# A change to a kernel

A Trainium2 kernel in raw Bass. Each change is traced through the code before it is run; then its result is given, and at the end why.

## The inputs

From the reference program:

~~~python
D_MODEL = 2048
BATCH = 1
SEQ = 256
DEPTH = 1
CHUNK = 64
N_META = 16
HEAD_DIM = 128
SB_HEADS = 8
FOX_HEADS = 8
SB_WIDTH = SB_HEADS * HEAD_DIM
FOX_WIDTH = FOX_HEADS * HEAD_DIM
MIX_WIDTH = SB_WIDTH + FOX_WIDTH
C_IN = 3 * SB_WIDTH + 4 * FOX_WIDTH + FOX_HEADS
Q_BLOCK = 128
PEER_HEADS = 8
PEER_TOPK = 16
N_KEYS = 128
N_EXPERTS = N_KEYS * N_KEYS
D_KEY = 256
PEER_BLOCK = 128
EPS = 1e-6
N_ATTN_HEADS = 8
ATTN_WIDTH = N_ATTN_HEADS * HEAD_DIM
MOBA_BLOCK = 256
MOBA_TOPK = 3
Q_CHUNK = 32
ROPE_THETA = 10000.0
SSM_WIDTH = D_MODEL // 2
SSM_GROUP = 16
SSM_GROUPS = SSM_WIDTH // SSM_GROUP
SSM_STATE = 64
FFN_HIDDEN = 5632
CONV_WIDTH = 3
N_BRANCHES = 2
N_MOD = 6
IN_WIDTH = 3 * ATTN_WIDTH + SSM_WIDTH + N_BRANCHES * D_MODEL
NEG_INF = -1e30
_drawn_inputs = setup_inputs
def setup_inputs(seed=0):
    out = dict(first_inputs(seed))
    for name, value in second_inputs(seed + 1).items():
        if name != "x":
            out[name + "_2"] = value
    return out
def setup_inputs(seed=0):
    import zlib
    import numpy as np
    out = dict(_drawn_inputs(seed))
    spreads = {}
    factors = {'fox_q_gain': 4.75,
     'fox_k_gain': 5.353,
     'sb_out_gain': 2.991,
     'fox_out_gain': 4.491,
     'norm_ffn': 2.714,
     'b_mod_2': 7.94,
     'norm1_g_2': 8.0,
     'q_norm_g_2': 8.0,
     'k_norm_g_2': 8.0,
     'ssm_lambda_re_2': 64.0,
     'ssm_lambda_im_2': 64.0,
     'ssm_log_dt_2': 64.0,
     'ssm_b_re_2': 64.0,
     'ssm_b_im_2': 64.0,
     'ssm_c_re_2': 64.0,
     'ssm_c_im_2': 64.0,
     'w_glu_2': 3.336,
     'b_glu_2': 196.793,
     'norm2_g_2': 8.0,
     'conv_b_2': 33.473}
    for name, (base, spread) in spreads.items():
        noise = np.random.default_rng([zlib.crc32(name.encode()), seed]).standard_normal(out[name].shape)
        drawn = base * np.exp(spread * noise) if base else spread * noise
        out[name] = __import__('jax').numpy.asarray(drawn.astype(out[name].dtype))
    for name, factor in factors.items():
        out[name] = (out[name] * factor).astype(out[name].dtype)
    return out
~~~

## The kernel

This version passes the check below. Parts that the changes do not touch are left out, as marked.

~~~python
from contextlib import ExitStack, contextmanager
import numpy as np
import concourse.bass as bass
from concourse import mybir
F32 = mybir.dt.float32
F32R = mybir.dt.float32r
BF16 = mybir.dt.bfloat16
I32 = mybir.dt.int32
U32 = mybir.dt.uint32
ALU = mybir.AluOpType
ACT = mybir.ActivationFunctionType
AX = mybir.AxisListType
P = 128
SEQ = 256
META = 16
KEYS = META + SEQ
D = 2048
KC = D // P
HEADS = 8
RING = 4
HALF = 1024
PAIRS = 2
# ... lines 23 to 26 left out
N_SUB = 128
# ... lines 28 to 31 left out
MOD_FIRST = 3
MOD_RING = 4
# ... lines 34 to 47 left out
FIRST = {}
_n = 0
for _name, _halves in STREAM:
    FIRST[_name] = _n
    _n += _halves
TOTAL = _n
SPLITS = {"h": 4, "merged": 8, "h2": 12, "h3": 16, "ys0": 17, "ya": 18, "ys": 20, "m2": 24, "h4": 28}
# ... lines 55 to 75 left out
def build(nc, d, out):
    ctx = ExitStack()
    with ctx:
# ... lines 79 to 93 left out
        sb_hi, sb_lo = parts("sb_parts", 8, 192)
# ... lines 95 to 103 left out
        whi = sb("whi", [P, PAIRS, HALF], F32R)
        wlo = sb("wlo", [P, PAIRS, HALF], F32R)
# ... lines 106 to 140 left out
        PS = ctx.enter_context(nc.psum_tensor("PS", [P, 8, 512], F32))
# ... lines 142 to 154 left out
        sq0 = region(0, KC, KEYS)
# ... lines 156 to 162 left out
        fox_y, sb_y = fox_q[:, :, META:], fox_k[:, :, META:]
# ... lines 164 to 179 left out
        fox_hi = split_view("fox_hi", at_big + 4 * 24304, 8, SEQ, SEQ)
        fox_lo = split_view("fox_lo", at_big + 4 * 26352, 8, SEQ, SEQ)
# ... lines 182 to 184 left out
        TAIL = 88
        qx = region(TAIL * SEQ, 16, SEQ)
        sx = region((TAIL + 16) * SEQ, 2, 16, N_SUB)
# ... lines 188 to 228 left out
        keysx = region((TAIL - 8) * SEQ, D)
        raw_in = [sem(f"raw_in{s}") for s in range(RING)]
        hi_ready = sem("hi_ready")
        lo_ready = sem("lo_ready")
        quarters_used = sem("quarters_used")
        in_f32, in_hi, in_ready = sem("in_f32"), sem("in_hi"), sem("in_ready")
        stage_hi, stage_lo = sem("stage_hi"), sem("stage_lo")
        x1_saved, x1_back, x0_again = sem("x1_saved"), sem("x1_back"), sem("x0_again")
        banks_free = sem("banks_free")
# ... lines 238 to 245 left out
        squares_mid, squares_pv, squares_end = (sem("squares_" + n) for n in "mid pv end".split())
        sums = sem("sums")
        added_mid, added_end = sem("added_mid"), sem("added_end")
        var_ready = sem("var_ready")
        rstd_ready = sem("rstd_ready")
        modw_in = [sem(f"modw_in{s}") for s in range(MOD_RING)]
        mod_added, gates_open = sem("mod_added"), sem("gates_open")
        modw_used = sem("modw_used")
# ... lines 254 to 265 left out
        sb_z, sb_soft, sb_vt, sb_v, sb_log, sb_after, sb_logw, sb_expw, sb_out, sb_free, sb_squared, sb_added, sb_summed = (
            sem("sb_" + n) for n in "z soft vt v log after logw expw out free squared added summed".split())
# ... lines 268 to 273 left out
        keys_in = sem("keys_in")
        sx_done = sem("sx_done")
        sx_copied = sem("sx_copied")
# ... lines 277 to 292 left out
        ask_high, ask_low = sem("ask_high"), sem("ask_low")
# ... lines 294 to 297 left out
        def _(sp):
# ... lines 299 to 302 left out
            for name, halves in STREAM:
                with sp.Fori(0, halves // RING) as g:
                    for s in range(RING):
                        sp.wait_ge(lo_ready, g * (2 * RING) + 2 * (FIRST[name] + s + 1))
                        sp.dma_start(raw[:, s, :], d[name][g * RING + s]).then_inc(raw_in[s], 16)
# ... lines 308 to 312 left out
        def _(pool):
# ... lines 314 to 331 left out
            with pool.Fori(0, MOD_EARLY) as part:
                for kc in range(KC):
                    pool.wait_ge(modw_used, part * KC + kc + 1)
                    pool.dma_start(modring[:, kc % MOD_RING, :],
                                   d["w_mod"][part * KC + kc]).then_inc(modw_in[kc % MOD_RING], 16)
# ... lines 337 to 347 left out
            pool.wait_ge(in_ready, SPLITS["h"] + 4)
# ... lines 349 to 353 left out
            def fetch_mid(kc):
                pool.wait_ge(modw_used, MOD_EARLY * KC + kc + 3)
                pool.dma_start(modring_mid[:, kc % 2, :], d["w_mod"][MOD_EARLY * KC + kc]).then_inc(modw_in[kc % MOD_RING], 16)
            fetch_mid(0)
            fetch_mid(1)
            for n in range(KC - 1):
                if n > 0:
                    pool.wait_ge(squares_mid, n + 1)
                    pool.wait_ge(added_mid, n - 1)
                    pool.tensor_tensor(sq0[:, 0, META:], sq0[:, 0, META:], sq0[:, n, META:], ALU.add).then_inc(added_mid, 1)
# ... lines 364 to 366 left out
            pool.dma_start(keysx[:, :], d["keys"]).then_inc(keys_in, 16)
# ... lines 368 to 397 left out
            for k in range(MOD_RING):
                pool.wait_ge(stage_lo, 46 + 2 * k)
                pool.dma_start(modring_late[:, k, :], d["w_mod"][MOD_FIRST * KC + k]).then_inc(modw_in[k], 16)
            for kc in range(MOD_RING, KC):
                pool.wait_ge(modw_used, MOD_FIRST * KC + kc + 1)
                pool.dma_start(modring_late[:, kc % MOD_RING, :],
                               d["w_mod"][MOD_FIRST * KC + kc]).then_inc(modw_in[kc % MOD_RING], 16)
            with pool.Fori(MOD_FIRST + 1, N_MOD) as part:
                for kc in range(KC):
                    pool.wait_ge(modw_used, part * KC + kc + 1)
                    pool.dma_start(modring_late[:, kc % MOD_RING, :],
                                   d["w_mod"][part * KC + kc]).then_inc(modw_in[kc % MOD_RING], 16)
# ... lines 410 to 428 left out
        def _(pe):
            CUT = 240
            def three(out, hi, lo, rhi, rlo, start, stop, cut=False, **more):
                pe.matmul(out, hi, rhi, start=start, stop=False, **more)
                if cut:
                    pe.matmul(out[:, 0:CUT], hi, rlo[:, 0:CUT], start=False, stop=False, **more)
                    pe.matmul(out[:, CUT:], hi, rlo[:, CUT:], start=False, stop=False, **more)
                else:
                    pe.matmul(out, hi, rlo, start=False, stop=False, **more)
                return pe.matmul(out, lo, rhi, start=False, stop=stop, **more)
# ... lines 439 to 445 left out
            def sum_squares(of, squared, added):
                pe.wait_ge(added, KC - 2)
                pe.matmul(PS[:, 7, 0:SEQ], ones[:, :], of[:, 0, :], start=True, stop=False)
                pe.wait_ge(squared, KC)
                pe.matmul(PS[:, 7, 0:SEQ], ones[:, :], of[:, KC - 1, :], start=False, stop=True).then_inc(sums, 1)
# ... lines 451 to 464 left out
            def dense_turn(name, chunk0, width, g, after=None, inputs=None, halves=None, shift=0, tiles=None, cuts=()):
                h0_ = FIRST[name]
                if True:
                    for c in range(4):
                        pe.wait_ge(banks_free, g * 4 + (chunk0 + c + 1))
                        for half in range(2):
                            for kc in range(8):
                                if kc % 4 == 0:
                                    pe.wait_ge(lo_ready, g * 16 + 2 * (RING + h0_ + 2 * c + half) + kc // 4 + 1)
                                    if inputs is not None and c == 0:
                                        pe.wait_ge(in_ready, inputs + 2 * half + kc // 4 + 1)
                                if tiles is not None and c == 0 and (half + kc == 0 or half * 8 + kc >= 12):
                                    pe.wait_ge(tiles, max(half * 8 + kc + 1, 12))
                                at_ = slice(kc * P, (kc + 1) * P)
                                hi, lo = tuple(t[:, half * 8:, :] for t in ((tok_hi, tok_lo) if name == "peer_u" else (up_hi, up_lo))) if halves is None else halves[half]
                                last = three(PS[:, (c + shift) % 4, 0:width], whi[:, half, at_], wlo[:, half, at_], hi[:, kc, :], lo[:, kc, :],
                                             half == 0 and kc == 0, half == 1 and kc == 7, c in cuts and half == 0 and kc == 3)
                                if kc % 4 == 3:
                                    last.then_inc(quarters_used, 1)
                        if after is not None:
                            after(c)
            def dense_step(name, chunk0, c, inputs=None, width=SEQ, cut=False):
                h0_ = FIRST[name]
                hi, lo = (t[:, :, KEYS - width:] for t in (hhi, hlo)) if name == "w_in" else (in_hi_, in_lo_)
                pe.wait_ge(banks_free, 4 + chunk0 + c - 1)
                for half in range(2):
                    for kc in range(8):
                        if kc % 4 == 0:
                            pe.wait_ge(lo_ready, 2 * (RING + h0_ + 2 * c + half) + kc // 4 + 1)
                            if inputs is not None:
                                pe.wait_ge(in_ready, inputs + 2 * half + kc // 4 + 1)
                        at_ = slice(kc * P, (kc + 1) * P)
# ... lines 497 to 501 left out
            def dense_half(name, chunk0, hi, lo, cuts=()):
                h0_ = FIRST[name]
                with pe.Fori(0, dict(STREAM)[name] // 8) as g:
                    for c in range(8):
                        pe.wait_ge(banks_free, g * 8 + (chunk0 + c + 1))
                        for kc in range(8):
                            if kc % 4 == 0:
                                pe.wait_ge(lo_ready, g * 16 + 2 * (RING + h0_ + c) + kc // 4 + 1)
                            at_ = slice(kc * P, (kc + 1) * P)
# ... lines 511 to 514 left out
            def spread(name, turns, staged):
                h0_ = FIRST[name]
                def body(g, opening, cut):
                    for b in range(4):
                        pe.wait_ge(stage_lo, g * 4 + (staged + b + 1))
                        for half in range(2):
                            if opening and b == 0 and half == 1:
                                pe.wait_ge(banks_free, 4 + 336 + 2 * FC)
                            for m in range(8):
                                if m % 4 == 0:
                                    pe.wait_ge(lo_ready, g * 16 + 2 * (RING + h0_ + 2 * b + half) + m // 4 + 1)
                                mm = half * 8 + m
                                at_ = slice(m * P, (m + 1) * P)
# ... lines 528 to 538 left out
            def spread_tokens(name, turns, staged, cuts):
                h0_ = FIRST[name]
                def body(g, opening, cut=False):
                    for b in range(4):
# ... lines 543 to 545 left out
                        for half in range(2):
                            if opens:
                                pe.wait_ge(banks_free, 4 + 88 + N_SUB - 2 + 2 * half)
                            for q in range(2):
                                pe.wait_ge(lo_ready, g * 16 + 2 * (RING + h0_ + 2 * b + half) + q + 1)
                                for t in range(2):
                                    o_ = slice(t * P, (t + 1) * P)
                                    for side in range(2):
                                        bank = PS[:, t * 4 + half * 2 + q, side * SEQ:(side + 1) * SEQ]
                                        at_ = slice((2 * q + side) * SEQ, (2 * q + side + 1) * SEQ)
# ... lines 556 to 584 left out
            def keep_warm(n, bank):
                for _ in range(n):
                    pe.matmul(PS[:, bank, 0:P], ones[:, :], ones[:, :], start=True, stop=True)
# ... lines 588 to 665 left out
            def beside_in(c):
                if c == 2:
                    pe.wait_ge(in_f32, 4)
# ... lines 669 to 704 left out
                    if c == b:
                        sb_scores(h)
                    if c == b + 1:
                        sb_later(h)
                        sb_values_turned(h)
                    if c == b + 5 and h == HEADS - 1:
                        sb_square_sum()
            def narrow(c):
                return c < 8 or c >= 48 or (c >= 24 and c % 3 == 0)
            for c in range(56):
# ... lines 715 to 732 stand in the diff
                if n == 0:
# ... lines 734 to 759 stand in the diff
            mod_turn(2, 7)
            dense("peer_u", 88, SEQ, (17, 18), cuts=(1,))
            dense("peer_u", 88, SEQ, (18, N_SUB // 4))
            spread_tokens("peer_v", N_SUB // 4, 0, (2, 10, 15, 17, 22, 26))
            for q in range(4):
                pe.wait_ge(acc_copied_a, q + 1)
                pe.wait_ge(acc_copied_v, q + 1)
                for c in range(4 * q, 4 * q + 4):
                    for t in range(2):
                        last = pe.transpose(PS[:, (c // 2 % 2) * 4 + q, (c % 2) * SEQ + t * P:(c % 2) * SEQ + (t + 1) * P],
# ... lines 770 to 778 left out
            pe.wait_ge(modw_used, N_MOD * KC + MOD_RING)
            pe.wait_ge(rstd_ready, 3)
            mod_sum_rows(modlate.rearrange("p a b -> p (a b)"), MOD_FIRST * KC, 7)
            keep_warm(8, 5)
# ... lines 783 to 865 left out
            pe.wait_ge(in_ready, SPLITS["ys0"])
            dense_half("w_glu", 280, ysh, ysl, cuts=(1,))
            pe.wait_ge(in_ready, SPLITS["ya"])
            dense_half("w_attn_br", 288, at_hi, at_lo, cuts=(1,))
            pe.wait_ge(in_ready, SPLITS["ys"])
# ... lines 871 to 874 left out
            def early_chunk(g, c):
                pe.wait_ge(banks_free, 336 + 4 * g + c + (3 if g == 0 and c < 2 else 1))
                for kc in range(KC):
                    half = kc // 8
                    if kc % 4 == 0:
                        pe.wait_ge(lo_ready, 2 * (RING + FIRST["w_up"] + 8 * g + 2 * c + half) + kc // 4 % 2 + 1)
                    if g == 0 and c == 0 and (kc == 0 or kc >= 12):
                        pe.wait_ge(early_lo, max(kc + 2, 13))
                    at_ = slice(kc % 8 * P, (kc % 8 + 1) * P)
# ... lines 884 to 896 left out
        def _(sc):
            s = Steps(sc, act_steps)
            f = sc.activation
            def split(g, first, n):
                for k in range(2):
                    m = first + n + k
                    sc.wait_ge(raw_in[m % RING], g * 32 + 16 * (m // RING + 1))
                    for q in range(2):
                        sc.wait_ge(quarters_used, g * 16 + (2 * m + q + 1))
                        f(whi[:, m % PAIRS, quarter(q)], raw[:, m % RING, quarter(q)], ACT.Copy).then_inc(hi_ready, 1)
# ... lines 907 to 927 left out
            def split_input(n, src, base, group, o, shift=None):
                for k in range(src.shape[1] // group):
                    sc.wait_ge(in_f32, n + k + 1)
                    if shift is not None:
                        for c in range(base + k * group, base + (k + 1) * group):
                            i = f(in_hi_[:, c, :], src[:, c - base, :], ACT.Identity, bias=shift(c))
                        i.then_inc(in_hi, 1)
                        continue
                    f((hhi if o == 0 else at_hi)[:, base + k * group:base + (k + 1) * group, :], src[:, k * group:(k + 1) * group, :],
                      ACT.Copy).then_inc(in_hi, 1)
# ... lines 938 to 966 left out
            for g in range(4):
                sc.wait_ge(x_in[g], 16)
                f(sq0[:, 4 * g:4 * g + 4, :], x0[:, 4 * g:4 * g + 4, :], ACT.Square).then_inc(squares, 1)
            for m in range(2):
                sc.wait_ge(raw_in[m], 16)
                sc.wait_ge(quarters_used, 2 * m + 2)
                f(whi[:, m, :], raw[:, m, :], ACT.Copy).then_inc(hi_ready, 2)
# ... lines 974 to 977 left out
            def split_quarter(m, q):
                if q == 0:
                    sc.wait_ge(raw_in[m % RING], 16 * (m // RING + 1))
                sc.wait_ge(quarters_used, 2 * m + q + 1)
                f(whi[:, m % PAIRS, quarter(q)], raw[:, m % RING, quarter(q)], ACT.Copy).then_inc(hi_ready, 1)
            def split_half(m):
                for q in range(2):
                    split_quarter(m, q)
            def beside_in(c):
# ... lines 987 to 1002 left out
                if c == 34:
                    sc.wait_ge(modw_used, MOD_EARLY * KC + MOD_RING)
                    sc.dma_start(xT[:, :, :], d["x"]).then_inc(x0_again, 16)
                for h in range(HEADS):
# ... lines 1007 to 1023 left out
                    if c == a + 5:
# ... lines 1025 to 1027 left out
                        f(fox_sq if h else fox_sum, fox_y[:, h, :], ACT.Square).then_inc(fa_squared, 1)
# ... lines 1029 to 1041 left out
                    if c == b + 5:
# ... lines 1043 to 1045 left out
                        f(sb_sq if h else sb_sum, sb_y[:, h, :], ACT.Square).then_inc(sb_squared, 1)
                if c == 49:
                    sc.wait_ge(mvar, 1)
                    f(rstd[:, 0, 0:SEQ], rstd[:, 0, 0:SEQ], ACT.Sqrt).then_inc(mrstd, 1)
                if c == 53:
                    sc.wait_ge(in_f32, SPLITS["h"] + 1)
                    f(fox_hi[:, 0:4, :], fox_y[:, 0:4, :], ACT.Copy).then_inc(in_hi, 1)
                    sc.wait_ge(mvar, 2)
                    f(rstd[:, 1, 0:SEQ], rstd[:, 1, 0:SEQ], ACT.Sqrt).then_inc(mrstd, 1)
            for c in range(56):
                beside_in(c)
                if c < 55:
# ... lines 1058 to 1067 stand in the diff
                    f(fox_q[:, n, META:], PS[:, c % 2, 0:SEQ], ACT.Copy)
                    f(sq16[:, n, META:], PS[:, c % 2, 0:SEQ], ACT.Square).then_inc(banks_free, 1)
                elif c < 16:
                    f(fox_k[:, n, :], PS[:, c % 2, 0:KEYS], ACT.Copy)
                    f(sq16[:, 8 + n, :], PS[:, c % 2, 0:KEYS], ACT.Square).then_inc(banks_free, 1)
                elif c < 24:
                    f(fox_v[:, n, :], PS[:, c % 2, 0:KEYS], ACT.Copy).then_inc(banks_free, 1)
                elif c >= 48:
                    f(gate1[:, n, META:], PS[:, c % 2, 0:SEQ], ACT.Sigmoid).then_inc(banks_free, 1)
                elif c % 3 == 0:
                    f(sb_q[:, h % 2, :], PS[:, c % 2, 0:SEQ], ACT.Copy, scale=SCALE).then_inc(banks_free, 1)
                elif c % 3 == 1:
# ... lines 1080 to 1088 stand in the diff
                f(ask_hi[:, c, :], xT[:, c, META:], ACT.Copy, scale=vecs[:, V_FFN + c:V_FFN + c + 1]).then_inc(ask_high, 1)
                f(sq0[:, c, META:], xT[:, c, META:], ACT.Square).then_inc(squares_mid, 1)
            sc.dma_start(d["x1"], xT[:, :, META:]).then_inc(x1_saved, 16)
# ... lines 1092 to 1097 stand in the diff
                if c == 1:
                    root(2)
# ... lines 1100 to 1110 stand in the diff
                f(ga[:, g * 4 + (start + k), :], PS[:, k, 0:SEQ], ACT.Gelu).then_inc(banks_free, 1)
            def gelu_out(start, turns):
                with sc.Fori(0, turns) as g:
# ... lines 1114 to 1121 stand in the diff
                if more:
# ... lines 1123 to 1131 stand in the diff
            sc.wait_ge(gates_added, 16 * TOPK * 2 * HEADS)
            sc.wait_ge(gated, 1)
            f(ev_first[0][:, :], ga[:, 112, :], ACT.Copy).then_inc(stage_hi, 1)
            gelu_out(124, 1)
            def state_steps(g):
                if g == 4:
                    sc.wait_ge(x1_saved, 16)
                    sc.dma_start(convw, d["convw"]).then_inc(lam_in, 16)
                    sc.dma_start(posi, d["pos"]).then_inc(lam_in, 16)
                    sc.dma_start(lamp[:, 0:3, :], d["lam"]).then_inc(lam_in, 16)
                if g == 5:
# ... lines 1143 to 1150 left out
            sc.wait_ge(modw_used, N_MOD * KC + MOD_RING)
# ... lines 1152 to 1158 left out
            split_input(SPLITS["h2"], h2b, 0, 4, META, lambda c: mod[:, c:c + 1])
# ... lines 1160 to 1186 left out
            def beside_in_2(c):
                if c == 1:
                    sc.wait_ge(in_ready, SPLITS["h3"])
# ... lines 1190 to 1196 left out
                if c == 58:
                    f(ysh[:, :, :], p2[:, 24:32, :], ACT.Copy).then_inc(in_hi, 1)
# ... lines 1199 to 1244 left out
            for k in range(16):
# ... lines 1246 to 1250 left out
                if k in (4, 5):
                    part = slice(4 * (k - 4), 4 * (k - 4) + 4)
                    sc.wait_ge(in_f32, SPLITS["ya"] + k - 3)
                    f(ya_hi[:, part, :], p2[:, 24 + 4 * (k - 4):28 + 4 * (k - 4), :], ACT.Copy).then_inc(in_hi, 1)
            def merged_high(q):
                sc.wait_ge(in_f32, SPLITS["ys"] + q + 1)
                to = mg_hi[:, 4 * q:4 * q + 4, :] if q < 2 else mhi[:, 4 * q - 8:4 * q - 4, :]
                f(to, h2b[:, 4 * q:4 * q + 4, :], ACT.Copy).then_inc(in_hi, 1)
# ... lines 1259 to 1323 left out
        def _(dv):
# ... lines 1325 to 1330 left out
            def split(g, first, n):
                for k in range(2):
                    m = first + n + k
                    for q in range(2):
                        dv.wait_ge(hi_ready, g * 16 + (2 * m + q + 1))
                        dv.tensor_tensor(wlo[:, m % PAIRS, quarter(q)], raw[:, m % RING, quarter(q)],
                                         whi[:, m % PAIRS, quarter(q)], ALU.subtract).then_inc(lo_ready, 1)
# ... lines 1338 to 1341 left out
            def split_input(n, src, base, group, o):
                for k in range(src.shape[1] // group):
                    dv.wait_ge(in_hi, n + k + 1)
                    where = slice(base + k * group, base + (k + 1) * group)
                    dv.tensor_tensor(at_lo[:, where, :], src[:, k * group:(k + 1) * group, :], at_hi[:, where, :],
                                     ALU.subtract).then_inc(in_ready, 1)
            def spread_in(name, turns, of, staged, last, lead=0, of_lead=None, beside=None):
                thi, tlo = (ev_hi, ev_lo) if name == "peer_v" else (dn_hi, dn_lo)
                def body(g, end, of, to=None, beside=None):
                    for k in range(4):
                        if not (end and k == 3):
                            dv.wait_ge(stage_hi, g * 4 + (staged + k + 2))
                            dv.tensor_tensor(tlo[:, (k + 1) % 2, :],
                                             to if to is not None and k == 3 else of(g * 4 + (k + 1)), thi[:, (k + 1) % 2, :],
                                             ALU.subtract).then_inc(stage_lo, 1)
# ... lines 1357 to 1371 left out
            def normalise(turn, width, x, h, group0, gain, shift=None, bank=7):
# ... lines 1373 to 1376 left out
                def first_split(k):
                    m, q = k // 2, k % 2
                    dv.wait_ge(hi_ready, 2 * m + q + 1)
                    dv.tensor_tensor(wlo[:, m, quarter(q)], raw[:, m, quarter(q)], whi[:, m, quarter(q)],
                                     ALU.subtract).then_inc(lo_ready, 1)
# ... lines 1382 to 1384 left out
                def low(k):
                    dv.wait_ge(in_hi, group0 + k + 1)
                    if shift is None:
                        dv.tensor_tensor(hlo[:, 4 * k:4 * k + 4, o:], h[:, 4 * k:4 * k + 4, :], hhi[:, 4 * k:4 * k + 4, o:],
                                         ALU.subtract).then_inc(in_ready, 1)
# ... lines 1390 to 1392 left out
                    i.then_inc(in_ready, 1)
                for k in range(4):
                    for c in range(4 * k, 4 * k + 4):
                        i = dv.scalar_tensor_tensor(h[:, c, :], x[:, c, :], gain(c), rstd[:, 0, 0:width], ALU.mult, ALU.mult)
                    i.then_inc(in_f32, 1)
# ... lines 1398 to 1406 left out
            def head_low_part(turn, width):
                dv.wait_ge(head_rstd, turn + 1)
                dv.tensor_tensor(root_lo[:, 0:width], rstd[:, 0, 0:width], root_hi[:, 0:width], ALU.subtract).then_inc(head_low, 1)
# ... lines 1410 to 1421 left out
            dv.memset(small[:, 26:27], 0.0).then_inc(lo_ready, 2 * RING)
            dv.memset(gmod[:, 15:16], 0.0).then_inc(quarters_used, 2 * PAIRS)
            dv.memset(small[:, 27:28], 0.0).then_inc(banks_free, 4)
            dv.memset(small[:, 28:29], 0.0).then_inc(modw_used, MOD_RING)
# ... lines 1426 to 1446 left out
            def accumulate(part, kc, acc, row):
                dv.wait_ge(modw_in[kc % MOD_RING], part * (KC // MOD_RING * 16) + (kc // MOD_RING + 1) * 16)
                dv.wait_ge(modw_used, part * KC + (kc + MOD_RING))
# ... lines 1450 to 1453 left out
                i.then_inc(modw_used, 1)
            def split_quarter(m, q):
                dv.wait_ge(hi_ready, 2 * m + q + 1)
                dv.tensor_tensor(wlo[:, m % PAIRS, quarter(q)], raw[:, m % RING, quarter(q)],
                                 whi[:, m % PAIRS, quarter(q)], ALU.subtract).then_inc(lo_ready, 1)
            def split_half(m):
                for q in range(2):
                    split_quarter(m, q)
# ... lines 1462 to 1494 left out
            def beside_in(c):
                if c < MOD_EARLY * KC:
                    part, kc = divmod(c, KC)
                    accumulate(part, kc, modacc[:, part, :], modring[:, kc % MOD_RING, :])
# ... lines 1499 to 1507 left out
                if c == 7:
                    dv.wait_ge(flog_ln, 1)
                    link(dv.scalar_tensor_tensor(logf, logf, 0.0, logt, ALU.min, ALU.subtract))
# ... lines 1511 to 1528 left out
                for h in range(HEADS):
                    f, b = FOX_AT + 3 * h, SB_AT + 3 * h
                    if c == f + 4:
                        dv.wait_ge(fa_out, h + 1)
                        move(fox_y[:, h, :], PS[:, 4, 0:SEQ]).then_inc(fa_free, 1)
# ... lines 1534 to 1537 left out
                    if c == b + 4:
                        dv.wait_ge(sb_out, h + 1)
                        move(sb_y[:, h, :], PS[:, 7, 0:SEQ]).then_inc(sb_free, 1)
# ... lines 1541 to 1547 left out
                if c in (50, 51):
                    dv.wait_ge(mrstd, 1)
                    for n in range(4 * (c - 50), 4 * (c - 50) + 4):
                        i = dv.scalar_tensor_tensor(fox_y[:, n, :], fox_y[:, n, :], vec(V_FOXG + n), rstd[:, 0, 0:SEQ], ALU.mult, ALU.mult)
                    link(i)
                if c == 52:
                    dv.wait_ge(banks_free, 4 + 52)
                    dv.tensor_tensor(fox_y[:, 0:4, :], fox_y[:, 0:4, :], gate1[:, 0:4, META:], ALU.mult).then_inc(in_f32, 1)
# ... lines 1556 to 1558 left out
                if c in (54, 55):
                    if c == 54:
                        dv.wait_ge(in_hi, SPLITS["h"] + 1)
                        dv.tensor_tensor(fox_lo[:, 0:4, :], fox_y[:, 0:4, :], fox_hi[:, 0:4, :], ALU.subtract).then_inc(in_ready, 1)
                    dv.wait_ge(mrstd, 2)
                    for n in range(4 * (c - 54), 4 * (c - 54) + 4):
                        i = dv.scalar_tensor_tensor(sb_y[:, n, :], sb_y[:, n, :], vec(V_SBG + n), rstd[:, 1, 0:SEQ], ALU.mult, ALU.mult)
                    if c == 55:
                        i.then_inc(in_f32, 1)
                        dv.wait_ge(banks_free, 4 + 55)
                        dv.tensor_tensor(fox_y[:, 4:7, :], fox_y[:, 4:7, :], gate1[:, 4:7, META:], ALU.mult).then_inc(in_f32, 1)
            for c in range(56):
                beside_in(c)
                if c < 55:
# ... lines 1573 to 1586 stand in the diff
                dv.scalar_tensor_tensor(ask_lo[:, c, :], xT[:, c, META:], vec(V_FFN + c), ask_hi[:, c, :],
                                        ALU.mult, ALU.subtract).then_inc(ask_low, 1)
            for c in range(KC):
                if c == 2:
                    keep_mod_rows(1, 6)
                split_half(FIRST["w_out"] + 2 * c + 2)
                if c > 0:
                    ask_low_tile(c - 1)
                split_half(FIRST["w_out"] + 2 * c + 3)
                dv.wait_ge(quarters_used, 2 * (PAIRS + FIRST["w_out"] + 2 * (c + 1)))
                dv.tensor_tensor(xT[:, c, META:], xT[:, c, META:], PS[:, (c + 2) % 4, 0:SEQ], ALU.add).then_inc(banks_free, 1)
                if c in MID_ADDED:
                    kc = MID_ADDED.index(c)
# ... lines 1600 to 1602 left out
            def low_tiles(k):
                dv.wait_ge(in_hi, SPLITS["merged"] + k + 1)
                tiles = slice(4 * k, 4 * k + 4)
                dv.tensor_tensor(tok_lo[:, tiles, :], hm[:, tiles, :], tok_hi[:, tiles, :], ALU.subtract).then_inc(in_ready, 1)
            def plain_tiles(k):
                for c in range(4 * k, 4 * k + 4):
                    i = dv.scalar_tensor_tensor(hm[:, c, :], xT[:, c, META:], vec(V_FFN + c), rstd[:, 0, 0:SEQ], ALU.mult, ALU.mult)
                i.then_inc(in_f32, 1)
            for c in range(KC):
                split_half(FIRST["w_query"] + 2 * c + 2)
                if c == 1:
                    dv.wait_ge(sums, 2)
                    link(dv.tensor_scalar(rstd[:, 1, 0:SEQ], PS[:, 7, 0:SEQ], 1.0 / D, EPS, ALU.mult, ALU.add))
                    dv.reciprocal(rstd[:, 0, 0:SEQ], rstd[:, 1, 0:SEQ]).then_inc(var_ready, 1)
                split_half(FIRST["w_query"] + 2 * c + 3)
# ... lines 1618 to 1621 left out
                if c in (3, 4, 7, 10):
                    plain_tiles((3, 4, 7, 10).index(c))
                if c in (5, 8, 11, 13):
                    low_tiles((5, 8, 11, 13).index(c))
                if c in (0, 2, 6, 9, 12, 14):
                    kc = len(MID_ADDED) + (0, 2, 6, 9, 12, 14).index(c)
                    accumulate(MOD_EARLY, kc, modmid[:, :], modring_mid[:, kc % 2, :])
                for n in (() if c == 0 else (0, 1) if c == 1 else (c,)):
                    dv.wait_ge(quarters_used, 2 * (PAIRS + FIRST["w_query"] + 2 * (n + 1)))
                    dv.tensor_tensor(qx[:, n, :], PS[:, n % 4, 0:SEQ], rstd[:, 0, 0:SEQ], ALU.mult).then_inc(banks_free, 1)
            v1, v2, vb = (small_t[:, k, :] for k in range(3))
            def low(u, n):
                m, q = FIRST["peer_u"] + 2 + n // 2, n % 2
                dv.wait_ge(hi_ready, u * 16 + (2 * m + q + 1))
                dv.tensor_tensor(wlo[:, m % PAIRS, quarter(q)], raw[:, m % RING, quarter(q)],
                                 whi[:, m % PAIRS, quarter(q)], ALU.subtract).then_inc(lo_ready, 1)
            def route_turn(u, half):
# ... lines 1639 to 1708 left out
            dv.tensor_tensor(ev_first[1][:, :], ga[:, 112, :], ev_first[0][:, :], ALU.subtract).then_inc(stage_lo, 1)
# ... lines 1710 to 1715 left out
            def beside_values(g, k):
# ... lines 1717 to 1747 left out
                if 14 <= g < 30 and k < 3:
# ... lines 1749 to 1751 left out
                    dv.wait_ge(modw_in[kc % MOD_RING], part * (KC // MOD_RING * 16) + (kc // MOD_RING + 1) * 16)
                    dv.wait_ge(modw_used, part * KC + kc + MOD_RING)
# ... lines 1754 to 1757 left out
                    i.then_inc(modw_used, 1)
# ... lines 1759 to 1787 left out
            def turns_left(n):
                sin, cos = s5_sin[n % 2], s5_cos[n % 2]
                dv.wait_ge(s5_raw, n + 1)
                dv.scalar_tensor_tensor(sin, cos, -ROUND, sin, ALU.add, ALU.subtract).then_inc(s5_angr, 1)
# ... lines 1792 to 1873 left out
            def beside_in_2(c):
# ... lines 1875 to 1888 left out
                if c == 8:
                    dv.wait_ge(mod_summed, 3)
                    add_mod(MOD_FIRST * KC, (N_MOD - MOD_FIRST) * KC, 7).then_inc(mod_added, 1)
# ... lines 1892 to 1911 left out
                if c == 59:
                    dv.wait_ge(in_hi, SPLITS["h3"] + 1)
                    dv.tensor_tensor(ysl[:, :, :], p2[:, 24:32, :], ysh[:, :, :], ALU.subtract).then_inc(in_ready, 1)
# ... lines 1915 to 1923 left out
            dv.memset(small[:, 26:27], 0.0).then_inc(in_f32, 2)
# ... lines 1925 to 1927 left out
            for k in range(16):
                if k % 2 == 0:
                    split(0, FIRST["w_attn_br"], k + 2)
                if k in (1, 2):
                    part = slice(24 + 4 * (k - 1), 28 + 4 * (k - 1))
                    dv.wait_ge(banks_free, 4 + 288)
                    dv.tensor_tensor(p2[:, part, :], p2[:, part, :], glug[:, 4 * (k - 1):4 * k, :], ALU.mult).then_inc(in_f32, 1)
                if k in (6, 7):
                    part = slice(4 * (k - 6), 4 * (k - 6) + 4)
                    dv.wait_ge(in_hi, SPLITS["ya"] + k - 5)
                    dv.tensor_tensor(ya_lo[:, part, :], p2[:, 24 + 4 * (k - 6):28 + 4 * (k - 6), :], ya_hi[:, part, :],
                                     ALU.subtract).then_inc(in_ready, 1)
# ... lines 1940 to 1943 left out
            def merged_low(q):
                hi, lo = (t[:, 4 * q:4 * q + 4, :] if q < 2 else m[:, 4 * q - 8:4 * q - 4, :]
                          for t, m in ((mg_hi, mhi), (mg_lo, mlo)))
                dv.wait_ge(in_hi, SPLITS["ys"] + q + 1)
                dv.tensor_tensor(lo, h2b[:, 4 * q:4 * q + 4, :], hi, ALU.subtract).then_inc(in_ready, 1)
            for k in range(16):
# ... lines 1950 to 1957 left out
                if k % 4 == 3:
                    i.then_inc(in_f32, 1)
                    dv.wait_ge(in_f32, SPLITS["ys"] + k // 4 + 1)
# ... lines 1961 to 1968 left out
            dv.tensor_tensor(early[:, 1, :, SEQ:SEQ + 2], mod[:, 48:64].unsqueeze(2).to_broadcast([P, KC, 2]),
                             early[:, 0, :, SEQ:SEQ + 2], ALU.subtract).then_inc(early_lo, 1)
            def early_low(c):
                dv.wait_ge(early_hi, c + 2)
                dv.scalar_tensor_tensor(early[:, 1, c, 0:SEQ], x2[:, c, :], gmod[:, c:c + 1], early[:, 0, c, 0:SEQ],
                                        ALU.mult, ALU.subtract).then_inc(early_lo, 1)
# ... lines 1975 to 2001 left out
            def low_part(t):
# ... lines 2003 to 2005 left out
                if t % 4 == 3:
                    i.then_inc(in_ready, 1)
            for c in range(EARLY + 4):
                split_quarter(FIRST["w_up"] + 2 * c + 2, 0)
                split_quarter(FIRST["w_up"] + 2 * c + 2, 1)
                if c == 1:
                    dv.wait_ge(sums, 4)
                    link(dv.tensor_scalar(rstd[:, 1, 0:SEQ], PS[:, 7, 0:SEQ], 1.0 / D, EPS, ALU.mult, ALU.add))
# ... lines 2014 to 2020 left out
                split_quarter(FIRST["w_up"] + 2 * c + 3, 0)
                for t in tiles_at(c - 1):
                    low_part(t)
                split_quarter(FIRST["w_up"] + 2 * c + 3, 1)
# ... lines 2025 to 2031 left out
            def up_turn(g, end=False):
                for k in range(4):
                    if end and k == 3:
                        dv.wait_ge(stage_hi, N_SUB + 1)
                        dv.tensor_tensor(dn_lo[:, 0, :], act[:, 0, :], dn_hi[:, 0, :], ALU.subtract).then_inc(stage_lo, 1)
# ... lines 2037 to 2058 left out
def kernel(x, meta_tokens, norm_mix, w_in, b_forget, fox_q_gain, fox_k_gain, sb_out_gain, fox_out_gain, w_out,
           norm_ffn, peer_w_query, peer_sub_keys, peer_u, peer_v, c_2, positions_2, w_mod_2, b_mod_2, norm1_g_2,
# ... lines 2061 to 2065 left out
    def columns(v):
        return np.asarray(v).reshape(-1, P).T
    def chunks(w):
        w = np.asarray(w).reshape(w.shape[0] // HALF, 8, P, w.shape[-1] // P, P)
        return w.transpose(3, 0, 2, 1, 4).reshape(-1, P, HALF)
    def rows_of(w):
        return w.reshape(-1, P, 2, HALF).transpose(0, 2, 1, 3).reshape(-1, P, HALF)
    a = {}
    rows = np.concatenate([np.asarray(meta_tokens), np.asarray(x)[0]], axis=0)
    a["x"] = rows.reshape(KEYS, KC, P).transpose(2, 1, 0)
    half = P // 2
    freq = (np.float32(10000.0) ** (-np.arange(half, dtype=np.float32) / np.float32(half))).astype(np.float32)
    bf = np.zeros((P, 1), np.float32)
    bf[:HEADS, 0] = np.asarray(b_forget)[0]
    vecs = [columns(v) for v in (norm_mix, sb_out_gain, fox_out_gain, fox_q_gain, fox_k_gain, norm_ffn, norm1_g_2,
                                 q_norm_g_2, k_norm_g_2, ssm_d_2, b_glu_2, norm2_g_2, b_mod_2, c_2)]
    vecs += [np.concatenate([freq, freq])[:, None], bf, np.zeros((P, 26), np.float32)]
    a["vecs"] = np.concatenate(vecs, axis=1)
    taps = np.concatenate([np.asarray(conv_w_2)[0], np.asarray(conv_b_2)], axis=0)
    a["convw"] = taps.reshape(4, 2, FC, P).transpose(3, 0, 2, 1).reshape(P, 4, 2 * FC)
    w_all = np.asarray(w_in)[0]
# ... lines 2087 to 2093 stand in the diff
    a["peer_u"] = a["peer_u"].reshape(N_SUB, N_SUB, 2, 8, P).transpose(1, 2, 4, 3, 0).reshape(-1, P, HALF)
    a["peer_v"] = np.asarray(peer_v)[0].reshape(N_SUB, N_SUB, D).transpose(1, 0, 2)
    a["peer_v"] = rows_of(np.roll(a["peer_v"], 16, axis=0))
    a["w_mod"] = np.asarray(w_mod_2)[0].reshape(KC, P, N_MOD, D).transpose(2, 0, 1, 3).reshape(N_MOD * KC, P, D)
    order = list(range(24, 32)) + list(range(24)) + list(range(32, 64))
    a["w_in_2"] = chunks(np.asarray(w_in_2)[0].reshape(D, 64, P)[:, order].reshape(D, 64 * P))
    a["w_glu"] = chunks(np.asarray(w_glu_2)[0])
    a["w_attn_br"] = chunks(np.asarray(w_attn_br_2)[0])
    a["w_ssm_br"] = chunks(np.asarray(w_ssm_br_2)[0])
    a["w_out_2"] = chunks(np.asarray(w_out_2)[0])
    up = chunks(np.asarray(w_up_2)[0]).reshape(2, FC, 2, P, HALF)
    a["w_up"] = up.transpose(1, 0, 2, 3, 4).reshape(-1, P, HALF)
    a["w_down"] = rows_of(np.asarray(w_down_2)[0])
    a["pos"] = np.broadcast_to(np.asarray(positions_2)[0], (P, SEQ))
    lam = [np.asarray(v)[0].reshape(32, P).T for v in (ssm_lambda_re_2, ssm_lambda_im_2)]
    lam.append(np.repeat(np.asarray(ssm_log_dt_2)[0].reshape(32, 2), half, axis=1).T)
    a["lam"] = np.stack(lam, axis=1)
    s5_b = np.zeros((8, 4, 2, 16, 2, 2, half), np.float32)
    s5_c = np.zeros((8, 2, half, 2, 4, 2, 16), np.float32)
    for part, (b, c) in enumerate(((ssm_b_re_2, ssm_c_re_2), (ssm_b_im_2, ssm_c_im_2))):
        b = np.asarray(b)[0].reshape(8, 4, 2, half, 16)
        c = np.asarray(c)[0].reshape(8, 4, 2, 16, half)
# ... lines 2116 to 2118 left out
    a["s5_b"] = s5_b.reshape(8, P, 2, P)
    a["s5_c"] = s5_c.reshape(8, P, 2, 4, 32).transpose(1, 2, 0, 3, 4).reshape(P, 2, 32, 32)
    nc = bacc.Bacc("TRN2", target_bir_lowering=False, num_devices=1)
    drams = {}
    for name in INPUTS:
        a[name] = np.ascontiguousarray(a[name])
# ... lines 2125 to 2132 left out
    return r.results[0]["y_dram"].transpose(2, 1, 0).reshape(1, SEQ, D)
~~~

## The check

Each version is built for the chip and then run in the instruction-level simulator with its race detector on. The run must end, and the outputs must be finite and agree with the reference within bounds. A version can fail by a data race, a semaphore race, a deadlock, NaN or inf, wrong values, a read of memory that it has not written, or a refusal by the build. The simulator fills memory that was never written with NaN and refuses most reads of bytes that still belong to an earlier tile.

## Change 1, to the kernel above

~~~diff
--- before.py
+++ after.py
@@ -715,18 +715,19 @@
                 dense_step("w_in", 0, c, 0 if c == 0 else None, SEQ if narrow(c) else KEYS)
                 beside_in(c)
             pe.wait_ge(modw_used, MOD_EARLY * KC + MOD_RING)
-            keep_warm(10, 6)
+            mixed = [(fox_hi, fox_lo, k) for k in range(4)] + [(sb_hi, sb_lo, k) for k in range(8)]
+            mixed += [(fox_hi, fox_lo, k) for k in range(4, 8)]
             for n in range(KC):
                 pe.wait_ge(banks_free, 56 + n + 1)
                 for half in range(2):
-                    hi, lo = (fox_hi, fox_lo) if half == 0 else (sb_hi, sb_lo)
                     for kc in range(8):
+                        hi, lo, tile = mixed[8 * half + kc]
                         if kc % 4 == 0:
                             pe.wait_ge(lo_ready, 2 * (RING + FIRST["w_out"] + 2 * n + half) + kc // 4 + 1)
                             if n == 0:
                                 pe.wait_ge(in_ready, SPLITS["h"] + 2 * half + kc // 4 + 1)
                         at_ = slice(kc * P, (kc + 1) * P)
-                        last = three(PS[:, (n + 2) % 4, 0:SEQ], whi[:, half, at_], wlo[:, half, at_], hi[:, kc, :], lo[:, kc, :],
+                        last = three(PS[:, (n + 2) % 4, 0:SEQ], whi[:, half, at_], wlo[:, half, at_], hi[:, tile, :], lo[:, tile, :],
                                      half == 0 and kc == 0, half == 1 and kc == 7, n in (1, 4) and half == 0 and kc == 3)
                         if kc % 4 == 3:
                             last.then_inc(quarters_used, 1)
@@ -734,26 +735,32 @@
                     mod_sum_rows(modacc.rearrange("p a b -> p (a b)"), MOD_EARLY * KC, 6)
                 if n == 3:
                     mod_turn(1, 6)
-            def squares_after(c):
-                if c == 0:
-                    sum_squares(sq0[:, :, META:], squares_mid, added_mid)
+            def key_scores(q4):
+                pe.wait_ge(banks_free, 4 + 72 + 4 * q4 + 4)
+                pe.wait_ge(keys_in, 16)
+                if q4 >= 2:
+                    pe.wait_ge(sx_copied, 4 * q4 - 6 if q4 == 2 else 6)
+                for t in range(2):
+                    for k in range(4):
+                        hp = q4 * 4 + k
+                        last = pe.matmul(PS[:, (6 if q4 == 1 else 4) + t, k * P:(k + 1) * P], qx[:, hp, t * P:(t + 1) * P],
+                                         keysx[:, hp * P:(hp + 1) * P], start=True, stop=True)
+                    last.then_inc(sx_done, 1)
+            def beside_query(g):
+                def after(c):
+                    if g == 0 and c == 0:
+                        sum_squares(sq0[:, :, META:], squares_mid, added_mid)
+                    if (g, c) in ((1, 2), (2, 2), (3, 2)):
+                        key_scores(g - 1)
+                return after
             asked = ((ask_hi[:, 0:8, :], ask_lo[:, 0:8, :]), (ask_hi[:, 8:, :], ask_lo[:, 8:, :]))
-            dense_turn("w_query", 72, SEQ, 0, squares_after, None, asked, tiles=ask_low, cuts=(1,))
+            dense_turn("w_query", 72, SEQ, 0, beside_query(0), None, asked, tiles=ask_low, cuts=(1,))
             for g in range(1, 4):
-                dense_turn("w_query", 72, SEQ, g, None, None, asked)
-            pe.wait_ge(banks_free, 4 + 88)
-            pe.wait_ge(keys_in, 16)
-            for n in range(8):
-                t, q4 = n // 4, n % 4
-                for k in range(4):
-                    hp = q4 * 4 + k
-                    last = pe.matmul(PS[:, n, k * P:(k + 1) * P], qx[:, hp, t * P:(t + 1) * P],
-                                     keysx[:, hp * P:(hp + 1) * P], start=True, stop=True)
-                last.then_inc(sx_done, 1)
-            pe.wait_ge(sx_copied, 8)
-            pe.wait_ge(modw_used, MOD_FIRST * KC + MOD_RING)
+                dense_turn("w_query", 72, SEQ, g, beside_query(g), None, asked)
             def mod_after(k):
                 if k == 0:
+                    key_scores(3)
+                    pe.wait_ge(modw_used, MOD_FIRST * KC + MOD_RING)
                     mod_sum_rows(modmid, KC, 7)
             dense_turn("peer_u", 88, SEQ, 0, mod_after, SPLITS["merged"], cuts=(1,))
             dense("peer_u", 88, SEQ, (1, 17), cuts=(1,))
@@ -1058,10 +1065,10 @@
                     split(0, FIRST["w_in"], 2 * c + 2)
                 else:
                     split_half(112)
-                    sc.wait_ge(in_f32, SPLITS["h"] + 3)
-                    f(fox_hi[:, 4:7, :], fox_y[:, 4:7, :], ACT.Copy).then_inc(in_hi, 1)
+                    sc.wait_ge(in_f32, SPLITS["h"] + 2)
                     sc.wait_ge(quarters_used, 2 * (PAIRS + 2 * 55 + 1))
-                    f(sb_hi, sb_y, ACT.Copy).then_inc(in_hi, 1)
+                    f(sb_hi[:, 0:4, :], sb_y[:, 0:4, :], ACT.Copy).then_inc(in_hi, 1)
+                    f(sb_hi[:, 4:8, :], sb_y[:, 4:8, :], ACT.Copy).then_inc(in_hi, 1)
                 sc.wait_ge(quarters_used, 2 * (PAIRS + 2 * (c + 1)))
                 n, h = c % 8, (c - 24) // 3
                 if c < 8:
@@ -1080,9 +1087,9 @@
                     f(sb_k[:, h % 2, 0:KEYS], PS[:, c % 2, 0:KEYS], ACT.Copy).then_inc(banks_free, 1)
                 else:
                     f(sb_v_[:, h % 2, 0:KEYS], PS[:, c % 2, 0:KEYS], ACT.Copy).then_inc(banks_free, 1)
+            split_half(113)
             sc.wait_ge(in_f32, SPLITS["h"] + 4)
-            f(fox_hi[:, 7, :], fox_y[:, 7, :], ACT.Copy).then_inc(in_hi, 1)
-            split_half(113)
+            f(fox_hi[:, 4:8, :], fox_y[:, 4:8, :], ACT.Copy).then_inc(in_hi, 1)
             for c in range(KC):
                 split(0, FIRST["w_out"], 2 * c + 2)
                 sc.wait_ge(banks_free, 4 + 56 + c + 1)
@@ -1092,6 +1099,11 @@
             def high_tiles(k):
                 sc.wait_ge(in_f32, SPLITS["merged"] + k + 1)
                 f(tok_hi[:, 4 * k:4 * k + 4, :], hm[:, 4 * k:4 * k + 4, :], ACT.Copy).then_inc(in_hi, 1)
+            def keep_scores(q4):
+                for t in range(2):
+                    sc.wait_ge(sx_done, 2 * q4 + t + 1)
+                    f(sx[:, t, q4 * 4:q4 * 4 + 4, :], PS[:, (6 if q4 == 1 else 4) + t, :].rearrange("p (a b) -> p a b", a=4),
+                      ACT.Copy).then_inc(sx_copied, 1)
             for c in range(KC):
                 split_half(FIRST["w_query"] + 2 * c + 2)
                 split_quarter(FIRST["w_query"] + 2 * c + 3, 0)
@@ -1100,11 +1112,10 @@
                 split_quarter(FIRST["w_query"] + 2 * c + 3, 1)
                 if c in (4, 6, 9, 11):
                     high_tiles((4, 6, 9, 11).index(c))
-            sc.wait_ge(x1_saved, 16)
-            for n in range(8):
-                sc.wait_ge(sx_done, n + 1)
-                f(sx[:, n // 4, (n % 4) * 4:(n % 4) * 4 + 4, :],
-                  PS[:, n, :].rearrange("p (a b) -> p a b", a=4), ACT.Copy).then_inc(sx_copied, 1)
+                if c == 11:
+                    sc.wait_ge(x1_saved, 16)
+                if c in (11, 12, 15):
+                    keep_scores((11, 12, 15).index(c))
             def gelus(g, start, k):
                 split(g, FIRST["peer_u"] + 2 * start, 2 * k + 2)
                 sc.wait_ge(quarters_used, g * 16 + 2 * (PAIRS + FIRST["peer_u"] + 2 * (start + k + 1)))
@@ -1114,8 +1125,10 @@
                     for k in range(4):
                         gelus(g, start, k)
             t_h = sx.rearrange("p t (h s) n -> p (t h) (s n)", s=2)
-            def route_turn(u, more):
+            def route_turn(u, more, opening=False):
                 gelus(u, 0, 0)
+                if opening:
+                    keep_scores(3)
                 gelus(u, 0, 1)
                 gelus(u, 0, 2)
                 sc.wait_ge(best_ready, u + 1)
@@ -1123,9 +1136,10 @@
                     f(st, t_h[:, u + 1, :], ACT.Copy).then_inc(row_ready, 1)
                 f(best, best, ACT.Exp, bias=small[:, 6:7], accum_out=small[:, 7:8]).then_inc(best_exp, 1)
                 gelus(u, 0, 3)
-            sc.wait_ge(sx_copied, 8)
+            sc.wait_ge(sx_copied, 6)
             f(st, t_h[:, 0, :], ACT.Copy).then_inc(row_ready, 1)
-            with sc.Fori(0, 15) as u:
+            route_turn(0, True, True)
+            with sc.Fori(1, 15) as u:
                 route_turn(u, True)
             route_turn(15, False)
             gelu_out(64, 15)
@@ -1573,14 +1587,15 @@
                     split(0, FIRST["w_in"], 2 * c + 2)
             split_half(112)
             dv.wait_ge(in_hi, SPLITS["h"] + 2)
-            dv.tensor_tensor(fox_lo[:, 4:7, :], fox_y[:, 4:7, :], fox_hi[:, 4:7, :], ALU.subtract)
-            dv.wait_ge(in_hi, SPLITS["h"] + 3)
-            dv.tensor_tensor(sb_lo, sb_y, sb_hi, ALU.subtract)
+            dv.tensor_tensor(sb_lo[:, 0:4, :], sb_y[:, 0:4, :], sb_hi[:, 0:4, :], ALU.subtract).then_inc(in_ready, 1)
             dv.wait_ge(banks_free, 4 + 56)
             dv.tensor_tensor(fox_y[:, 7, :], fox_y[:, 7, :], gate1[:, 7, META:], ALU.mult).then_inc(in_f32, 1)
+            split_quarter(113, 0)
+            dv.wait_ge(in_hi, SPLITS["h"] + 3)
+            dv.tensor_tensor(sb_lo[:, 4:8, :], sb_y[:, 4:8, :], sb_hi[:, 4:8, :], ALU.subtract).then_inc(in_ready, 1)
+            split_quarter(113, 1)
             dv.wait_ge(in_hi, SPLITS["h"] + 4)
-            dv.tensor_tensor(fox_lo[:, 7, :], fox_y[:, 7, :], fox_hi[:, 7, :], ALU.subtract).then_inc(in_ready, 3)
-            split_half(113)
+            dv.tensor_tensor(fox_lo[:, 4:8, :], fox_y[:, 4:8, :], fox_hi[:, 4:8, :], ALU.subtract).then_inc(in_ready, 1)
             dv.wait_ge(x0_again, 16)
             def ask_low_tile(c):
                 dv.wait_ge(ask_high, c + 1)
@@ -2087,7 +2102,8 @@
     order = list(range(24, 48)) + [8 * r + h for h in range(8) for r in range(3)] + list(range(48, 56))
     a["w_in"] = chunks(w_all[:, :56 * P].reshape(D, 56, P)[:, order].reshape(D, 56 * P))
     a["w_f"] = w_all[:, 56 * P:].reshape(KC, P, HEADS).transpose(1, 0, 2)
-    a["w_out"] = chunks(np.roll(np.asarray(w_out)[0], HALF, axis=0))
+    mixed = np.roll(np.asarray(w_out)[0], HALF, axis=0).reshape(4, D // 4, D)[[0, 2, 3, 1]]
+    a["w_out"] = chunks(mixed.reshape(D, D))
     a["w_query"] = chunks(np.asarray(peer_w_query)[0])
     a["keys"] = np.asarray(peer_sub_keys)[0].reshape(16 * N_SUB, P).T
     a["peer_u"] = np.asarray(peer_u)[0]
~~~

### Trace

1. Inventory, in diff order.
 - PE w_out: `keep_warm(10, 6)` goes. Table `mixed` picks the tile and parts for each kc.
 - PE query: `key_scores(q4)` runs inside the query turns, banks 4/5 (6/7 for q4=1). It waits on `banks_free`, `keys_in` and `sx_copied`, and increments `sx_done`. The fourth call and the `modw_used` wait move behind peer_u chunk 0.
 - ACT c=55 and after: `sb_hi` in two pieces, `fox_hi[:, 4:8]` last, `split_half(113)` earlier.
 - ACT query: `keep_scores` at c=11, 12, 15, with the `x1_saved` wait at c=11.
 - ACT routing: turn 0 is peeled, with `keep_scores(3)` inside it; `sx_copied` is waited to 6, not 8.
 - DVE: the low parts follow the new order, one `in_ready` each.
 - Host: rows of w_out are permuted.

2. Do weights and tiles still pair? Rolling by HALF gives fox 0-7, sb 0-7. In blocks of 512 rows (four tiles), `[[0, 2, 3, 1]]` gives fox 0-3, sb 0-3, sb 4-7, fox 4-7. `mixed` is fox 0-3, sb 0-7, fox 4-7: the same sequence. `chunks` gives half 0 the first 1024 rows, and `mixed[8 * half + kc]` follows that.

3. `in_f32`, base 4: fox_y 0:4 gives 5, the last sb_y multiply 6, fox_y 4:7 gives 7, fox_y 7 gives 8. ACT waits 6 for sb_y and 8 for `fox_y[:, 4:8]`. The sb_y multiplies of c=54 precede the incrementing one on the strict FIFO DVE, so both sb pieces are covered.

4. `in_hi`: 5 (fox 0:4), 6 (sb 0:4), 7 (sb 4:8), 8 (fox 4:8). DVE waits 6, 7, 8 before the matching subtracts. `in_ready` becomes 5, 6, 7, 8. PE at n=0 waits 4+2*half+kc//4+1 = 5, 6, 7, 8 for exactly those quarters. Pool's `SPLITS["h"] + 4` is still met only by the last. The `quarters_used` wait of 226 still stands before the first sb_hi write.

5. Can the reordering at c=55 lock? ACT: split 112, sb copies, sigmoid (`banks_free` 60), split 113 (needs `quarters_used` 228, all of w_in), then in_f32 8. DVE: split 112, sb_lo first piece, waits 60, fox_y 7, quarter 0 of 113 (`hi_ready` 227, posted before ACT waits for 8), then the rest. PE's lo_ready waits are 233 to 236; starting from 8, half 112 brings 234 and half 113 brings 236. No cycle.

6. Removed `keep_warm` wrote bank 6 with its own start; later bank 6 groups do not need its contents.

7. Score matmuls: is qx ready? `key_scores(q4)` waits 4+72+4*q4+4: 80, 84, 88, 92. DVE adds one `banks_free` per qx tile from 76, so 80 means tiles 0-3, and 92 tiles 0-15. Correct operands, and the same legal fp32 matmuls as before.

8. Banks. Query chunks use 0-3. q4=0 writes 4/5 after chunk 6. q4=1 writes 6/7 after chunk 10; the variance read of bank 7 was at DVE c=1, ahead of the increment reaching 84. q4=2 reuses 4/5 and waits sx_copied 2, both q4=0 copies. q4=3 waits 6, covering q4=2. `mod_sum_rows(modmid, KC, 7)` then follows a wait of 6, past the bank 7 copy (number 4). Who reads bank 6 after `mod_turn(1, 6)` is in left-out lines; they cannot be checked against the new write at chunk 10. Bank 0 for peer_u chunk 0 waits banks_free 89, so query chunk 12 has been read.

9. Locks between PE and ACT. PE stops after chunk 14 for sx_copied 2. ACT at c=11 has split only chunk 12, needs sx_done 2 (posted after chunk 6) and x1_saved, so it proceeds. At c=12 it needs sx_done 4, posted after chunk 10. At c=15 it first needs chunk 15 finished, which PE runs after key_scores(2); then 6 is there. In peer_u turn 0, gelus(0, 0, 0) needs only PE chunk 0. PE then waits banks_free 92 and copied 6, both already due, and posts 7 and 8 for keep_scores(3).

10. `keys_in` is now needed after chunk 6 instead of after chunk 15. The keysx DMA comes after Pool's addition loop and three left-out lines. Were the last mid fetches ahead of it, kc=15 would need `modw_used` 50, reached when DVE accumulates kc=13 at query c=9 (given ten tiles in MID_ADDED), which PE stopped after chunk 6 would never allow. `added_mid` 14 is demanded by PE at chunk 0, so that loop itself cannot contain those fetches ahead of its last addition. Whether they stand in the three lines or in the block after the DMA is not printed, so this stays a risk.

11. Early write to sx. Region elements 26624 to 30720 were formerly written after all of the query. The x1_saved wait suggests that xT shares them. ACT's c=11 runs `high_tiles(3)` first, waiting in_f32 12, which `plain_tiles(3)` posts after the last xT read; then x1_saved covers the DMA. fox_lo (26352 to 28400) was last read in w_out. ask_hi is written while PE still reads fox_lo and DVE still uses xT, so it can lie in neither. Other views there are left out.

12. Routing start. `t_h[:, 0, :]` is hp 0 and 1, from q4=0; a wait of 6 is ample. Turn u copies row u+1; rows 6 and 7 first need q4=3, at u=5. By then keep_scores(3) has run earlier on the strict FIFO ACT, and waits on best_ready follow later row_ready increments. qx and keysx are still read by PE when row_ready first rises; gelus(0, 0, 0) writes ga tile 0, and if ga starts where the region does, tiles 80-103 are reached only in `gelu_out(64, 15)`. DVE route scratch is not printed.

13. Peeling: turn 0 plus `Fori(1, 15)` plus turn 15 is sixteen turns, with constants accepted by the same helper in turn 15. The `modw_used` 52 wait still precedes the modmid sum, and DVE finishes kc=15 at query c=14.

14. Weighing: every printed count, bank and pairing closes. The riskiest new access is the sx write at c=11, closed by `high_tiles` then `sc.wait_ge(x1_saved, 16)`. What remains is the position of the keys DMA behind the mid fetches (a hang) and hidden readers of bank 6 or scratch over qx (a race). The forecast is a pass, with deadlock as the next likeliest.

Verdict before the run: it passes the check (chance of passing: 75 in 100).

### Result

The version failed with a semaphore race.

~~~text
SemaphoreRace: Activation (I-21590) increments semaphore 115:banks_free from 92 to 93 and is not ordered after PE (I-7996)'s wait for it >= 92, which can be met by DVE (I-26293) (incremented it to 92) and also by this update: on hardware the wait may pass after either.
~~~

## Trying a fix

The message sets Activation's increment of `banks_free` to 93 against PE's wait for 92, which DVE's increment to 92 should meet. That wait is in `key_scores(3)`: 4 + 72 + 12 + 4 = 92. The change put the call behind peer_u chunk 0. Chunk 0 itself waits only for 89; its `quarters_used` increments release `gelus(0, 0, 0)`, whose increment is the 93rd. Nothing orders it after DVE's last query additions, so 91 plus Activation's one could pass for qx tile 15. The removed `pe.wait_ge(banks_free, 4 + 88)` supplied that order. It has to return before chunk 0, leaving the score matmuls behind it. The peer_u waits for 90 to 92 get the same cover. `key_scores(0)` to `key_scores(2)` meet only DVE increments in printed lines.

~~~diff
--- before.py
+++ after.py
@@ -763,4 +763,5 @@
                     pe.wait_ge(modw_used, MOD_FIRST * KC + MOD_RING)
                     mod_sum_rows(modmid, KC, 7)
+            pe.wait_ge(banks_free, 4 + 88)
             dense_turn("peer_u", 88, SEQ, 0, mod_after, SPLITS["merged"], cuts=(1,))
             dense("peer_u", 88, SEQ, (1, 17), cuts=(1,))
~~~

Activation's increment to 93 now follows chunk 0, which follows a wait that only DVE's 92 can meet; the later wait for 92 is therefore safe. No lock arises: DVE's last addition needs query chunk 15 and splits that PE has already released. The added risk is small. What could still show is a hidden reader of bank 6, or routing scratch of DVE over qx or keysx while `key_scores(3)` reads them. Chance of passing: 77 in 100.

The patched version passed the check.

The run confirms that the wait before peer_u chunk 0 cures the fault in the simulator; the patched version was not run on a chip. Chunk 0 gives up its overlap with the multiply of qx tile 15; it already followed the multiply of tile 14, because DVE splits its first half only after that. The wait could also stand inside chunk 0, ahead of its last `quarters_used` increment. "DVE's last query additions" and "DVE's last addition" are wrong: the update is `ALU.mult` into `qx[:, n, :]`. The peer_u waits for 90 and 91 do not need the cover: the increments they count come before DVE's split of peer_u half 0, so Activation's increment after chunk 0 is ordered after them. Only the wait for 92 in `key_scores(3)` needs it.

## Why change 1 failed

A wait for at least a count is safe from a further increment if that increment is ordered after the wait, or after all the increments that the wait counted; here neither held. This is how the tools judged the wait in `key_scores(3)`. Before the change, the removed wait stood ahead of the work that releases ACT, so it gave the first of these orders. A chip could read stale qx too (not run).

The trace in hindsight. Step 7 went wrong. It said "92 tiles 0-15", having counted only DVE's increments. That holds for the waits of q4 = 0 to 2, which come before any peer_u chunk, but not for q4 = 3. Step 9 repeated it: "PE then waits banks_free 92 and copied 6, both already due". The 92 was not shown to be due, since the same step noted that gelus(0, 0, 0) needs only PE chunk 0. Step 8 even had chunk 0's own wait for 89, but used it only for bank 0.

Step 14's claim that every printed count closes is therefore false. The hang that step 10 kept open, the keys DMA behind the mid fetches, did not occur in the patched version, which leaves that order as it was.

To carry over. When a wait on a counting semaphore moves behind work whose consumer increments the same semaphore, list every engine that can add to it before the wait. Then check that the new increment cannot stand in for the one the wait was meant to see.
